# A change to a kernel

A Trainium2 kernel in raw Bass. Each change is traced through the code before it is run; then its result is given, and at the end why.

## The inputs

From the reference program:

~~~python
D_MODEL = 1024
BATCH = 1
SEQ = 256
DEPTH = 2
RET_HEADS = 4
RET_DK = 64
RET_DV = 64
RET_CHUNK = 128
ROPE_BASE = 10000.0
RWKV_HEADS = 6
RWKV_HEAD = 64
RWKV_W = RWKV_HEADS * RWKV_HEAD
DECAY_LORA = 64
AAA_LORA = 64
GATE_LORA = 128
RWKV_GN_EPS = 64e-5
GLA_HEADS = 4
GLA_DK = 48
GLA_DV = 96
GLA_GATE_LORA = 16
GLA_GATE_NORMALIZER = 16.0
GLA_CHUNK = 64
D_MIX = RET_HEADS * RET_DV + RWKV_W + GLA_HEADS * GLA_DV
PEER_HEADS = 8
PEER_NKEYS = 128
PEER_NEXPERTS = PEER_NKEYS * PEER_NKEYS
PEER_QDIM = 256
PEER_QHALF = PEER_QDIM // 2
PEER_TOPK = 16
PEER_BLOCK = 128
NORM_EPS = 1e-6
HEAD_NORM_EPS = 1e-5
RET_SIZES = (RET_HEADS * RET_DK, RET_HEADS * RET_DK, RET_HEADS * RET_DV, RET_HEADS * RET_DV)
RWKV_SIZES = (RWKV_W, RWKV_W, RWKV_W, DECAY_LORA, AAA_LORA, GATE_LORA)
GLA_SIZES = (GLA_HEADS * GLA_DK, GLA_HEADS * GLA_DK, GLA_HEADS * GLA_DV, GLA_GATE_LORA, GLA_HEADS * GLA_DV)
GROUP_SIZES = (sum(RET_SIZES), sum(RWKV_SIZES), sum(GLA_SIZES))
def setup_inputs(seed: int = 0) -> dict:
    key = jax.random.key(seed)
    ks = iter(jax.random.split(key, 32))
    nrm = lambda shape, scale: jax.random.normal(next(ks), shape, jnp.float32) * scale
    L = DEPTH
    return {
        "x": nrm((BATCH, SEQ, D_MODEL), 1.0),
        "norm_mix": 1.0 + nrm((L, D_MODEL), 0.02),
        "norm_ffn": 1.0 + nrm((L, D_MODEL), 0.02),
        "norm_final": 1.0 + nrm((D_MODEL,), 0.02),
        "w_in": nrm((L, D_MODEL, D_IN), D_MODEL ** -0.5),
        "w_out": nrm((L, D_MIX, D_MODEL), D_MIX ** -0.5),
        "rwkv_mu": jax.random.uniform(next(ks), (L, sum(RWKV_SIZES)), jnp.float32),
        "rwkv_w_up": nrm((L, DECAY_LORA, RWKV_W), 0.5 * DECAY_LORA ** -0.5),
        "rwkv_w_bias": jax.random.uniform(next(ks), (L, RWKV_W), jnp.float32, -6.0, 1.0),
        "rwkv_a_up": nrm((L, AAA_LORA, RWKV_W), AAA_LORA ** -0.5),
        "rwkv_a_bias": nrm((L, RWKV_W), 0.5),
        "rwkv_g_up": nrm((L, GATE_LORA, RWKV_W), GATE_LORA ** -0.5),
        "rwkv_k_k": 0.85 + nrm((L, RWKV_W), 0.1),
        "rwkv_k_a": 1.0 + nrm((L, RWKV_W), 0.1),
        "rwkv_r_k": nrm((L, RWKV_HEADS, RWKV_HEAD), 0.1),
        "rwkv_ln_w": 1.0 + nrm((L, RWKV_W), 0.02),
        "rwkv_ln_b": nrm((L, RWKV_W), 0.02),
        "gla_gk_up": nrm((L, GLA_GATE_LORA, GLA_HEADS * GLA_DK), GLA_GATE_LORA ** -0.5),
        "gla_gk_bias": nrm((L, GLA_HEADS * GLA_DK), 0.5),
        "gla_norm_w": 1.0 + nrm((L, GLA_HEADS * GLA_DV), 0.02),
        "peer_w_q": nrm((L, D_MODEL, PEER_HEADS * PEER_QDIM), D_MODEL ** -0.5),
        "peer_sub_keys": nrm((L, PEER_HEADS, 2, PEER_NKEYS, PEER_QHALF), PEER_QHALF ** -0.5),
        "peer_u": nrm((L, PEER_NEXPERTS, D_MODEL), D_MODEL ** -0.5),
        "peer_v": nrm((L, PEER_NEXPERTS, D_MODEL), PEER_TOPK ** -0.5),
    }
def setup_inputs(seed=0):
    import zlib
    import numpy as np
    out = dict(_drawn_inputs(seed))
    spreads = {}
    factors = {'norm_final': 9.046,
     'rwkv_ln_w': 2.903,
     'rwkv_ln_b': 3.049,
     'gla_norm_w': 2.971,
     'norm_ffn': 3.118}
    for name, (base, spread) in spreads.items():
        noise = np.random.default_rng([zlib.crc32(name.encode()), seed]).standard_normal(out[name].shape)
        drawn = base * np.exp(spread * noise) if base else spread * noise
        out[name] = __import__('jax').numpy.asarray(drawn.astype(out[name].dtype))
    for name, factor in factors.items():
        out[name] = (out[name] * factor).astype(out[name].dtype)
    return out
~~~

## The kernel

This version passes the check below. Parts that the changes do not touch are left out, as marked.

~~~python
from contextlib import ExitStack
import numpy as np
import concourse.bass as bass
from concourse import mybir
F32 = mybir.dt.float32
F32R = mybir.dt.float32r
U32 = mybir.dt.uint32
F16 = mybir.dt.float16
I32 = mybir.dt.int32
ALU = mybir.AluOpType
ACT = mybir.ActivationFunctionType
AX = mybir.AxisListType
P = 128
S = 256
NT = S // P
D = 1024
DC = D // P
# ... lines 18 to 23 left out
N_IN = 15
N_CH = 8
N_OUT = 4
OUT_CHUNKS = [0, 1, 5, 6, 7, 2, 3, 4]
N_EARLY = 5
PH, TOPK, NKEYS = 8, 16, 128
NEG = -3.0e38
N_BODY, EXP_BODY, FREE, QB = 32, 7, 9, 10
N_QUAD = S // 4
ONES = 5
LATE = 4 * QB
SCRATCH = 75
GATE_SCALE = 2.0 ** 15
D_FEW, P_MANY = (2, 6), (0, 1, 3, 4, 5, 7)
# ... lines 38 to 44 stand in the diff
NC = sum(CAND_ROWS)
XC_PIECES, SM_PIECES, ROW_PIECES = 7, 2, 3
N_PIECES = XC_PIECES + SM_PIECES + ROW_PIECES
FIRST_PIECE = 8
ROW_AT = np.concatenate([[0], np.cumsum(CAND_ROWS)[:-1]])
C_MIX, C_FFN, C_MU, C_WB, C_AB, C_KK, C_KA, C_RK, C_GB = 0, 8, 16, 27, 30, 33, 36, 39, 42
N_COLS = 44
W_WA, W_G, W_GK = 0, 384, 768
N_SMALL = 1024
K_ID, K_IOTA = 0, 128
N_CONST = 256
# ... lines 56 to 65 left out
def trunk(nc, x_in, w_in, w_out, cols, small, rows, norm_final, w_q, keys, u_t, v_t, const, xconst, out):
    with ExitStack() as ctx:
# ... lines 68 to 70 left out
        def sem(name, per_layer=True):
            s = ctx.enter_context(nc.semaphore(name))
            if per_layer:
                layer_sems.append(s)
            return s
        X = sb("x_res", [P, NT, D])
        HT = sb("h_t", [P, DC, S])
        HTH = sb("h_t_hi", [P, DC, S], F32R)
        HTL = sb("h_t_lo", [P, DC, S], F32R)
        RING = sb("w_ring", [P, 2, 2048])
        EH = sb("expert_hi", [P, 4, 512], F32R)
        EL = sb("expert_lo", [P, 4, 512], F32R)
# ... lines 83 to 94 left out
        BIG = sb("big", [P, BIGW])
        PS = ctx.enter_context(nc.psum_tensor("ps", [P, 8, 512], F32))
# ... lines 97 to 154 left out
        OT = HT
        OUTW = BIG[:, outw_at:outw_at + 2048]
# ... lines 157 to 175 left out
        DECODE = PS[:, 0:4, :].rearrange("p b n -> p (b n)").rearrange("p (m u n) -> p m u n", m=8, u=16)
# ... lines 177 to 209 left out
        var_ready, sd_ready = sem("var_ready"), sem("sd_ready")
        rot_ready, rot_done, rot_out = sem("rot_ready"), sem("rot_done"), sem("rot_out")
        score_done, score_out, ret_o, ret_o_out = sem("score_done"), sem("score_out"), sem("ret_o"), sem("ret_o_out")
        gk_done, gk_out, gln_ready = sem("gk_done"), sem("gk_out"), sem("gln_ready")
        gd_ready, ge_ready, gx_ready, gs_done, gs_out = sem("gd_ready"), sem("ge_ready"), sem("gx_ready"), sem("gs_done"), sem("gs_out")
        gla_o, gla_o_out = sem("gla_o"), sem("gla_o_out")
        gacc_zero, gacc_full = sem("gacc_zero"), sem("gacc_full")
        silu_ready, gcum_ready, sq_ready = sem("silu_ready"), sem("gcum_ready"), sem("sq_ready")
        hvar_ready, hsd_ready, hrstd_ready = sem("hvar_ready"), sem("hsd_ready"), sem("hrstd_ready")
        rwkv_affine = sem("rwkv_affine")
# ... lines 220 to 225 stand in the diff
        dve_step, act_step, pool_step = sem("dve_step"), sem("act_step"), sem("pool_step")
        gdiff_ready, gexp_ready, sel_ready, sel_done, sel_out = sem("gdiff_ready"), sem("gexp_ready"), sem("sel_ready"), sem("sel_done"), sem("sel_out")
        gate_high = sem("gate_high")
        uring = [sem("u0_landed"), sem("u1_landed")]
        u_lo_pool = sem("u_lo_pool")
        u_hi, u_lo, u_done, u_act = sem("u_hi"), sem("u_lo"), sem("u_done"), sem("u_act")
        stage1_done, ones_ready, u_mul = sem("stage1_done"), sem("ones_ready"), sem("u_mul")
        hot_eq, hot_gate, quad_done, quad_out = (sem(n) for n in ("hot_eq", "hot_gate", "quad_done", "quad_out"))
        vring = [sem("v0_landed"), sem("v1_landed")]
        v_hi, v_lo, a_hi, a_lo, v_done = sem("v_hi"), sem("v_lo"), sem("a_hi"), sem("a_lo"), sem("v_done")
        v_top, peer_out = sem("v_top"), sem("peer_out")
        final_row, y_ready, y_scaled, stored = (sem(n, False) for n in ("final_row", "y_ready", "y_scaled", "stored"))
        ring_landed = [ring0_landed, ring1_landed]
        def lows_made(i, m):
            return w_lo, 4 * i + m + 1
# ... lines 241 to 251 stand in the diff
            if few:
                return (u_lo, 2 * (j - 1) + D_FEW.index(m) + 1) if m in D_FEW else (u_lo_pool, 8 + 6 * (j - 1) + P_MANY.index(m) + 1)
            if m in D_MANY:
                return u_lo, 2 * (FREE - 1) + 6 * (j - FREE) + D_MANY.index(m) + 1
            return u_lo_pool, 8 + 6 * (FREE - 1) + 2 * (j - FREE) + P_FEW.index(m) + 1
        block = ctx.enter_context(nc.Block())
        early = layer_sems[:layer_sems.index(sc_out) + 1]
        @block.sync
        def _(sp):
            def first_loads(l):
                sp.dma_start(COLS[:, :], cols[l]).then_inc(first_landed, 16)
                sp.dma_start(RING[:, 0, :], w_in[l, 0]).then_inc(first_landed, 16)
            def second_load(l):
                sp.dma_start(RING[:, 1, :], w_in[l, 1]).then_inc(second_landed, 16)
            def param_piece(l, i):
                if i < SM_PIECES:
                    w = N_SMALL // SM_PIECES
                    s = slice(w * i, w * (i + 1))
                    dma = sp.dma_start(SM[:, s], small[l, :, s])
                elif i < SM_PIECES + XC_PIECES:
                    w = N_XCONST // XC_PIECES
                    s = slice(w * (i - SM_PIECES), w * (i - SM_PIECES + 1))
                    dma = sp.dma_start(XC[:, s], xconst[:, s])
                else:
                    w = 1152 // ROW_PIECES
                    s = slice(w * (i - SM_PIECES - XC_PIECES), w * (i - SM_PIECES - XC_PIECES + 1))
# ... lines 278 to 282 left out
            first_loads(0)
            second_load(0)
            sp.sem_inc(go, 1)
            for l in range(L):
                if l == 0:
                    for i in range(N_PIECES):
                        param_piece(0, i)
                src = ([w_in[l, g] for g in range(N_IN)] + [w_out[l, g] for g in range(N_OUT)]
                       + [w_q[l, g] for g in range(PH)])
                for n in range(2, N_RING):
# ... lines 293 to 303 stand in the diff
                    sp.wait_ge(*freed(n))
                    sp.dma_start(RING[:, i, :], u_t[l, i]).then_inc(uring[i], 16)
                def next_u(j, few):
                    for i in range(2):
                        sp.wait_ge(*u_lows_made(4 * i + 2, j - 1, few))
                        sp.wait_ge(*u_lows_made(4 * i + 3, j - 1, few))
                        sp.dma_start(RING[:, i, :], u_t[l, 2 * j + i]).then_inc(uring[i], 16)
                for i in range(2):
                    sp.wait_ge(u_lo_pool, 4 * i + 4)
                    sp.dma_start(RING[:, i, :], u_t[l, 2 + i]).then_inc(uring[i], 16)
# ... lines 314 to 320 left out
                for i in range(2):
                    sp.wait_ge(*u_lows_made(4 * i + 2, N_BODY - 1, False))
                    sp.wait_ge(*u_lows_made(4 * i + 3, N_BODY - 1, False))
                    sp.dma_start(RING[:, i, :], v_t[l, i]).then_inc(vring[i], 16)
                def next_v(j, i):
                    sp.wait_ge(v_lo, 8 * j + 4 * i - 4)
                    sp.dma_start(RING[:, i, :], v_t[l, 2 * j + i]).then_inc(vring[i], 16)
# ... lines 328 to 361 left out
        def _(pe):
            pe.wait_ge(const_landed, 16)
            def turn_h(k):
                for t in range(NT):
                    pe.wait_ge(diag_ready, NT * k + t + 1)
                    for c in range(DC):
# ... lines 368 to 371 left out
            def split_products(i, bank, k=None):
                for m in range(4):
                    pe.wait_ge(*lows_made(i, m))
                    w_hi_m = EH[:, m, :].rearrange("p (c n) -> p c n", c=4)
                    w_lo_m = EL[:, m, :].rearrange("p (c n) -> p c n", c=4)
                    o = PS[:, bank, m // 2 * 256:(m // 2 + 1) * 256]
                    for c in range(4):
                        d = 4 * (m % 2) + c
                        if k is not None and m < 2:
                            pe.wait_ge(h_lo, DC * k + d + 1)
                        pe.matmul(o, w_hi_m[:, c, :], HTH[:, d, :], start=d == 0, stop=False)
                        pe.matmul(o, w_hi_m[:, c, :], HTL[:, d, :], start=False, stop=False)
                        mm = pe.matmul(o, w_lo_m[:, c, :], HTH[:, d, :], start=False, stop=d == DC - 1)
                    mm.then_inc(w_done, 1)
            def split_rows(i, bank, half):
                for t in range(NT) if half is None else [half]:
                    o = PS[:, bank, t * 256:(t + 1) * 256]
                    for m in range(4):
                        pe.wait_ge(*lows_made(i, m))
                        w_hi_m = EH[:, m, :].rearrange("p (c n) -> p c n", c=2)
                        w_lo_m = EL[:, m, :].rearrange("p (c n) -> p c n", c=2)
                        for c in range(2):
                            d = 2 * m + c
                            h_hi, h_lo = HTH[:, d, t * P:(t + 1) * P], HTL[:, d, t * P:(t + 1) * P]
                            pe.matmul(o, h_hi, w_hi_m[:, c, :], start=d == 0, stop=False)
                            pe.matmul(o, h_hi, w_lo_m[:, c, :], start=False, stop=False)
                            mm = pe.matmul(o, h_lo, w_hi_m[:, c, :], start=False, stop=d == DC - 1)
                        if t == NT - 1:
                            mm.then_inc(w_done, 1)
            def group(g, half=None):
                if g >= 4 and half != 1:
                    pe.wait_ge(proj_out, g - 3)
                if g < N_CH:
                    split_products(g, g % 4, 0 if g == 0 else None)
                else:
                    split_rows(g, g % 4, half)
            def lora():
                pe.wait_ge(params_landed, 16 * N_PIECES * (l + 1))
                pe.wait_ge(tanh_ready, 1)
                for c in range(CT):
                    o = slice(c % 2 * 256, c % 2 * 256 + 256)
# ... lines 413 to 452 left out
            def units():
# ... lines 454 to 456 left out
                def unit(u):
                    k, h = divmod(u, NH)
                    c, r = h // 2, slice(64 * (h % 2), 64 * (h % 2) + 64)
# ... lines 460 to 467 left out
                pe.wait_ge(proj_out, N_IN)
                for u in range(12):
                    k, h = divmod(u, NH)
                    c, r = h // 2, slice(64 * (h % 2), 64 * (h % 2) + 64)
                    e = u // 2
                    for i in range(2):
                        at = slice(k * P + 64 * i, k * P + 64 * i + 64)
                        mm = pe.matmul(PS[64 * i:64 * i + 64, 2 * (u % 2), e * 64:(e + 1) * 64], AR[r, c, k, 0, 64 * i:64 * i + 64], BT[r, c, at],
# ... lines 476 to 485 left out
            tiles = [slice(0, 64), slice(64, 128)]
# ... lines 487 to 539 left out
            def chunks():
                pe.wait_ge(mix_ready, 2)
                turn_out(0, N_EARLY)
                pe.wait_ge(ot_out, 2)
# ... lines 544 to 546 left out
                def halves(h):
                    return h // 2, slice(64 * (h % 2), 64 * (h % 2) + 64)
                def x_part(k):
                    for h in range(NH):
                        c, r = halves(h)
                        mm = pe.matmul(PS[:, 4 * (h % 2), c * 64:(c + 1) * 64], MASKED[:, k * NH + h, 2, :], VTOK[:, k, h * 64:(h + 1) * 64],
                                       start=k == 0 or c == 0, stop=k == 0, skip_group_check=k == 1)
# ... lines 554 to 563 left out
                out_product(0, 1, 0)
                u_part(0)
                out_product(0, 1, 1)
                pe.wait_ge(chunk_u_out, 1)
                for h in range(NH):
                    hc = slice(h * 64, (h + 1) * 64)
# ... lines 570 to 572 left out
                for h in range(NH):
                    c, r = halves(h)
                    o, hc = PS[r, 3, c * 64:(c + 1) * 64], slice(h * 64, (h + 1) * 64)
# ... lines 576 to 579 left out
                for f in range(2):
                    out_product(1, 1, f)
                pe.wait_ge(state_out, 1)
                for h in range(NH):
                    c, r = halves(h)
                    mm = pe.matmul(PS[:, 4 * (h % 2), c * 64:(c + 1) * 64], AR[r, c, 1, 0, :], STATE[r, c, :], start=False, stop=True, skip_group_check=True)
                mm.then_inc(chunk_x, 1)
                pe.wait_ge(chunk_o_out, 1)
                for h in range(NH):
                    c, r = halves(h)
                    pe.matmul(o_bank(h), AR[r, c, 1, 1, :], STATE[r, c, :], start=c == 0, stop=False, skip_group_check=True)
                for h in range(NH):
                    pe.matmul(o_bank(h), MASKED[:, NH + h, 3, :], VTOK[:, 1, h * 64:(h + 1) * 64], start=False, stop=False, skip_group_check=True)
                u_part(1)
                out_product(2, 1, 0)
                pe.wait_ge(chunk_u_out, 2)
                for h in range(NH):
                    mm = pe.matmul(o_bank(h), MASKED[:, NH + h, 1, :], XU[:, 1, h * 64:(h + 1) * 64], start=False, stop=True, skip_group_check=True)
                mm.then_inc(chunk_o, 1)
                out_product(2, 1, 1)
                for f in range(2):
                    out_product(3, 1, f)
# ... lines 602 to 609 left out
            def scores(b, bank):
                for i in range(2):
                    r = slice(64 * i, 64 * i + 64)
# ... lines 613 to 627 left out
            def level(n, bank):
                if n:
                    pe.wait_ge(gx_ready, n)
                for t in range(NT if n < 8 else 1):
                    for h in range(GH):
                        r, b = slice(64 * (h % 2), 64 * (h % 2) + 64), h // 2
                        at = (2 * t + b) * 64
                        if n < 7:
                            for i in range(2):
                                s = slice(t * P + 64 * i, t * P + 64 * i + 64)
                                lhs, rhs = (GQK[r, 2 + b, s], GQK[r, b, s]) if n == 0 else (GX[r, n % 2, b, s], GX[r, n % 2, b, s])
                                mm = pe.matmul(PS[64 * i:64 * i + 64, bank + h % 2, at:at + 64], lhs, rhs, start=True, stop=True)
                        elif n == 7:
                            mm = pe.matmul(PS[0:64, bank + h % 2, at:at + 64], GX[r, n % 2, b, t * P:t * P + 64], GX[r, n % 2, b, t * P + 64:(t + 1) * P],
# ... lines 642 to 644 left out
                mm.then_inc(gs_done, 1)
            def gla_outputs():
                pe.wait_ge(proj_out, N_IN)
                pe.wait_ge(gacc_full, 3)
                for t in range(NT):
                    for h in range(GH):
                        o = PS[:, 1 + 2 * t, h * GDV:(h + 1) * GDV]
                        v = [ZGLA[:, j, h * GDV:(h + 1) * GDV] for j in range(NT)]
                        if t == 0:
                            mm = pe.matmul(o, GACC[:, 0, h, :], v[0], start=True, stop=True)
                        else:
# ... lines 656 to 661 stand in the diff
                        mm = pe.transpose(PS[:, 2 * t + i // 4, (i % 4) * P:(i % 4 + 1) * P], HN[:, t, c * P:(c + 1) * P], ident)
                    mm.then_inc(ot_done, 1)
            def out_product(i, t, f):
                n = N_IN + i // 2
                pe.wait_ge(*loaded(n))
                w = (OUTW if n == N_IN + 2 else RING[:, n % 2, :]).rearrange("p (c n) -> p c n", c=2)
                return pe.matmul(PS[:, 4 + 2 * t + f, :], OT[:, i, t * P:(t + 1) * P], w[:, i % 2, f * 512:(f + 1) * 512],
# ... lines 669 to 696 stand in the diff
                        if t:
                            pe.wait_ge(sc_out, m + 1)
                        pe.wait_ge(q_out, 2 * m + 2 if t == 0 else PH)
                        for i in range(4):
                            b = 4 * m + i
                            mm = pe.matmul(PS[:, m, i * P:(i + 1) * P], QT[:, b, t * P:(t + 1) * P], KEYS[:, b * P:(b + 1) * P],
                                           start=True, stop=True)
                        mm.then_inc(sc_done, 1)
            def turn_sel():
                pe.wait_ge(sel_ready, 1)
                for i, src in enumerate((I1F, I2F, GATE)):
# ... lines 708 to 710 left out
            def u_half(m, j, few):
# ... lines 712 to 724 left out
                w_hi = EH[:, m % 4, :].rearrange("p (c n) -> p c n", c=4)
                w_lo = EL[:, m % 4, :].rearrange("p (c n) -> p c n", c=4)
                o = PS[:, 4 + e % 2, 0:S]
                for c in range(4):
                    d = 4 * f + c
                    pe.matmul(o, w_hi[:, c, :], HTH[:, d, :], start=d == 0, stop=False)
                    pe.matmul(o, w_hi[:, c, :], HTL[:, d, :], start=False, stop=False)
                    mm = pe.matmul(o, w_lo[:, c, :], HTH[:, d, :], start=False, stop=d == DC - 1)
# ... lines 733 to 740 left out
            def u_and_quads(j, after):
                for m in range(8):
                    u_half(m, j, False)
                    if m in after:
                        i = after.index(m)
                        quad(i, 3 * (j - QB) + i)
            def v_half(m, j, first):
# ... lines 748 to 750 left out
                for t in range(NT):
# ... lines 752 to 754 left out
                    pe.matmul(o, a_hi_t, EH[:, m % 4, :], start=start, stop=False, skip_group_check=True)
                    pe.matmul(o, a_hi_t, EL[:, m % 4, :], start=False, stop=False, skip_group_check=True)
                    mm = pe.matmul(o, a_lo_t, EH[:, m % 4, :], start=False, stop=True, skip_group_check=True)
                mm.then_inc(v_done, 1)
            def v_ending():
                for t in range(NT):
                    for m in range(4, 8):
# ... lines 762 to 766 left out
                        pe.matmul(o, a_hi_t, EH[:, m % 4, :], start=False, stop=False, skip_group_check=True)
                        pe.matmul(o, a_hi_t, EL[:, m % 4, :], start=False, stop=False, skip_group_check=True)
                        mm = pe.matmul(o, a_lo_t, EH[:, m % 4, :], start=False, stop=True, skip_group_check=True)
# ... lines 770 to 856 left out
        def _(act):
# ... lines 858 to 871 left out
            def h_split(col, k):
                for c in range(DC):
                    if c % 2 == 0:
                        act.wait_ge(h_turned, 4 * k + c // 2 + 1)
                    act.activation(HTH[:, c, :], PS[:, 4 - 4 * k + c // 2, c % 2 * S:(c % 2 + 1) * S], ACT.Identity, scale=COLS[:, col + c:col + c + 1]).then_inc(h_hi, 1)
            def landed(i):
                n = SPLIT[i]
                if n == 1:
                    act.wait_ge(second_landed, 16 * l + 16)
                else:
# ... lines 882 to 888 stand in the diff
                    w_high(i, m)
            def first_split(m):
                act.copy(EH[:, m, :], RING[:, 0, m * 512:(m + 1) * 512]).then_inc(w_hi, 1)
            def w_split_in(g):
                w_split(g)
            def evac_group(g):
                act.wait_ge(*group_done(g))
                ps = PS[:, g % 4, :].rearrange("p (b n) -> p b n", b=2)
                if g < 6:
                    if g == 0:
# ... lines 899 to 901 left out
                    ins = act.copy(RAW[:, g % 2, :, 1:257], ps)
                elif g == 6:
                    ins = act.mul(GQK[:, 0:2, :], ps, float(GDK) ** -0.5)
                elif g == 7:
                    ins = act.copy(GQK[:, 2:4, :], ps)
                elif g < 12:
                    ins = act.copy(ZRET[:, :, (g - 8) * 256:(g - 7) * 256], ps)
                else:
                    ins = act.copy(ZGLA[:, :, (g - 12) * 256:(g - 11) * 256], ps)
                ins.then_inc(proj_out, 1)
            def u_split(m, j, first):
                if m % 4 == 0:
                    act.wait_ge(uring[m // 4], 16 * (j + 1))
                if first and m < 4:
                    act.wait_ge(w_done, 4 * len(SPLIT) - 3 + m)
                else:
                    act.wait_ge(u_done, 8 * j + m - 3)
                act.copy(EH[:, m % 4, :], RING[:, m // 4, (m % 4) * 512:(m % 4 + 1) * 512]).then_inc(u_hi, 1)
# ... lines 920 to 933 left out
            def ones(at, n):
                act.activation(ACTS[:, at, :], KONST[:, 0:1].unsqueeze(2).broadcast_to([P, n, S]), ACT.Identity, bias=1.0, scale=0.0).then_inc(ones_ready, 1)
# ... lines 936 to 975 left out
            def v_split(m, j, first):
# ... lines 977 to 982 left out
                act.copy(EH[:, m % 4, :], RING[:, m // 4, (m % 4) * 512:(m % 4 + 1) * 512]).then_inc(v_hi, 1)
            def a_split(e, j, first):
# ... lines 985 to 991 left out
                act.copy(AH[:, e % 2, :], ACTS[:, 4 * j + e, :]).then_inc(a_hi, 1)
# ... lines 993 to 1000 left out
            for l in range(L):
# ... lines 1002 to 1006 left out
                def gates_of_decay():
                    for c in range(CT):
                        o = slice(c % 2 * 256, c % 2 * 256 + 256)
# ... lines 1010 to 1053 left out
                for i in range(NT):
                    act.wait_ge(gg_done, i + 1)
                    act.copy(GG[:, i, :], PS[:, 6 + i, 0:390]).then_inc(gg_out, 1)
# ... lines 1057 to 1059 left out
                for i in range(NT):
                    act.wait_ge(vtok_done, i + 1)
                    act.copy(VTOK[:, i, :], PS[:, 4 + i, 0:384]).then_inc(vtok_out, 1)
# ... lines 1063 to 1075 left out
                act.copy(TI[:, :, :], EYEB.unsqueeze(1).broadcast_to([P, 12, 64])).then_inc(eye_ready, 1)
                act.activation(GACC[64:128, 0:2, :, 0:64], EYEB[64:128].unsqueeze(1).unsqueeze(1).broadcast_to([64, NT, GH, 64]), ACT.Identity, scale=0.0).then_inc(gacc_full, 1)
                w_split_in(12)
                for t in range(NT):
                    act.wait_ge(rot_done, t + 1)
                    act.copy(QKT[:, :, t * P:(t + 1) * P], PS[:, 6 + t, :].rearrange("p (b n) -> p b n", b=4)).then_inc(rot_out, 1)
# ... lines 1082 to 1084 left out
                act.copy(TB[:, :, :], EYEB.unsqueeze(1).broadcast_to([P, 12, 64])).then_inc(eye_ready, 1)
# ... lines 1086 to 1091 left out
                act.copy(HN[:, :, 0:256], PS[:, 6:8, 0:256]).then_inc(ret_o_out, 1)
                level_exp(8)
                act.wait_ge(gs_out, 7)
                act.copy(GACC[0:64, 0:2, :, 0:64], GAC[0:64]).then_inc(gacc_full, 1)
                act.copy(GACC[64:128, 0:2, :, 64:128], GAC[64:128]).then_inc(gacc_full, 1)
# ... lines 1097 to 1099 left out
                for t in range(NT):
                    act.wait_ge(gla_o, t + 1)
                    act.copy(HN[:, t, 640:1024], PS[:, 1 + 2 * t, 0:384]).then_inc(gla_o_out, 1)
# ... lines 1103 to 1111 left out
                act.wait_ge(proj_out, N_IN)
                act.activation(ZRET[:, :, 768:1024], ZRET[:, :, 768:1024], ACT.Silu).then_inc(silu_ready, 1)
                act.activation(ZGLA[:, :, 384:768], ZGLA[:, :, 384:768], ACT.Silu).then_inc(silu_ready, 1)
                for i in range(2):
                    act.wait_ge(bk_done, i + 1)
                    act.copy((BTOK, KTOK)[i], PS[:, 4 + i, 0:384]).then_inc(bk_out, 1)
                act.wait_ge(hvar_ready, 1)
                act.activation(STAT[:, 80:96], STAT[:, 64:80], ACT.Sqrt).then_inc(hsd_ready, 1)
                act.wait_ge(z_out, 10)
                act.copy(TT[0:64, :, 0:64], TB[0:64, :, :]).then_inc(tt_full, 1)
                act.copy(TT[64:128, :, 64:128], TB[64:128, :, :]).then_inc(tt_full, 1)
                for t in range(NT):
# ... lines 1124 to 1150 stand in the diff
                            u_split(m, 0, True)
                    for m in range(4):
                        act.wait_ge(sc_done, 4 * t + m + 1)
                        act.copy(SC[:, 16 * t + 4 * m:16 * t + 4 * m + 4, :], PS[:, m, :].rearrange("p (b n) -> p b n", b=4)).then_inc(sc_out, 1)
                u_body(0)
                act.sem_inc(passed, 1)
                with act.Fori(1, EXP_BODY - 1) as j:
                    u_body(j)
                    ones(bass.ds(LATE - ONES + ONES * j, ONES), ONES)
                for e in range(4):
                    u_pair(e, EXP_BODY - 1)
                    u_gelu(e, EXP_BODY - 1)
                    if e == 1:
                        ones(slice(LATE + ONES * (EXP_BODY - 2), LATE + ONES * (EXP_BODY - 1)), ONES)
# ... lines 1165 to 1167 left out
                ones(slice(LATE - ONES + ONES * EXP_BODY, SCRATCH), SCRATCH - LATE + ONES - ONES * EXP_BODY)
                act.wait_ge(stage1_done, 1)
                for e in range(4):
                    u_pair(e, FREE - 1)
                    u_gelu(e, FREE - 1)
                    if e < 3:
                        ones(slice(SCRATCH + 8 * e, SCRATCH + 8 * e + 8), 8)
                pair = IDXQ[:, :, :].rearrange("p q (m t) -> p m q t", m=2)
                def index_rows(i):
                    act.wait_ge(sel_done, i + 1)
                    act.copy(pair[:, 1 - i], PS[:, i, 0:S].rearrange("p (q t) -> p q t", t=4)).then_inc(sel_out, 1)
# ... lines 1179 to 1184 left out
                act.copy(IOTAH, iota).then_inc(sel_out, 1)
# ... lines 1186 to 1190 left out
                act.copy(GATET[:, :], GATEH).then_inc(sel_out, 1)
# ... lines 1192 to 1231 left out
        def _(dve):
# ... lines 1233 to 1246 left out
                dve.reciprocal(STAT[:, m + 2:m + 3], STAT[:, m:m + 1]).then_inc(rstd_turned, 1)
                dve.wait_ge(rstd_turned, NT * k + t + 1)
            def scaled_diagonal(k, t):
                m = 8 * k + 4 + t
                inverse_norm(k, t)
                dve.tensor_scalar(DIAG[:, t, :], ident, STAT[:, m + 2:m + 3], None, ALU.mult).then_inc(diag_ready, 1)
            def h_lows(col, k):
                for c in range(DC):
                    dve.wait_ge(h_hi, DC * k + 2 * (c // 2) + 2)
                    dve.scalar_tensor_tensor(HTL[:, c, :], PS[:, 4 - 4 * k + c // 2, c % 2 * S:(c % 2 + 1) * S], COLS[:, col + c:col + c + 1],
# ... lines 1257 to 1263 stand in the diff
            def mix(g):
                dve.wait_ge(proj_out, g + 1)
                r = RAW[:, g % 2, :, :]
                link(dve.tensor_tensor(TMP[:, 0:2, :], r[:, :, 0:256], r[:, :, 1:257], ALU.subtract))
                for b in range(2):
                    n = 2 * g + b
                    if n < 11:
                        ins = dve.scalar_tensor_tensor(FM[:, n, :], TMP[:, b, :], COLS[:, C_MU + n:C_MU + n + 1], r[:, b, 1:257], ALU.mult, ALU.add)
                    else:
                        ins = dve.tensor_copy(FM[:, n, :], r[:, b, 1:257])
# ... lines 1274 to 1296 left out
            def keys_scaled():
                for c in range(CT):
                    ins = dve.tensor_scalar(KT[:, c, :], SIGA[:, c, 1, :], 1.0, col(C_KA, c), ALU.subtract, ALU.mult)
# ... lines 1300 to 1311 left out
            def rows_of_a():
                dve.wait_ge(exp_ready, 1)
                for c in range(CT):
                    for k in range(NT):
                        s = slice(k * P, (k + 1) * P)
# ... lines 1317 to 1330 left out
            def gla_gates():
                dve.wait_ge(gln_ready, 1)
                link(dve.scalar_tensor_tensor(GX[:, 0, :, :], GB[:, :, :], 0.0, GE[:, 0, :, :], ALU.min, ALU.subtract))
# ... lines 1334 to 1337 left out
            def rwkv_units():
                mask2 = XC[:, X_MASK2:X_MASK2 + 256].unsqueeze(1).broadcast_to([P, 2, 256])
                halves = [slice(k * NH, (k + 1) * NH) for k in range(NT)]
                tiles = [slice(0, 64), slice(64, 128)]
# ... lines 1342 to 1408 left out
            def rwkv_out():
# ... lines 1410 to 1415 left out
                for t in range(NT):
                    o = O[:, t, :].rearrange("p (h n) -> p h n", h=NH)
                    ins = dve.tensor_tensor(o, o, STAT[:, 32 + 6 * t:38 + 6 * t].unsqueeze(2).broadcast_to([P, NH, 64]), ALU.subtract)
# ... lines 1419 to 1432 left out
            def rotate(t):
# ... lines 1434 to 1440 left out
                link(dve.tensor_tensor(ROT[:, t, :, 0, :], ROT[:, t, :, 0, :], tmp, ALU.subtract))
# ... lines 1442 to 1468 left out
            def final_products(t, f):
                s = slice(f * 512, (f + 1) * 512)
# ... lines 1471 to 1484 left out
            def topk():
# ... lines 1486 to 1540 left out
                link(dve.tensor_tensor(GATE[:, :, :], TOPV[:, :, :], TOPV[:, :, 0:1].broadcast_to([P, 16, 16]), ALU.subtract))
                dve.sem_inc(gdiff_ready, 1)
                at = DECODE[:, 7, :, :]
                dve.tensor_copy(PICK[:, :, :], ROWKEY[:, :, 0:1].broadcast_to([P, 16, 16]))
                link(dve.tensor_copy(at, POS[:, :, :].bitcast(U32)))
# ... lines 1546 to 1552 left out
                for i in range(1, 17):
                    if i < 16:
                        counted(dve.tensor_scalar(DECODE[:, i % 7, :, :], at, float(ROW_AT[i]), None, ALU.is_ge))
# ... lines 1556 to 1562 left out
                counted(dve.scalar_tensor_tensor(COLN[:, :, :], at, 128.0, PICK[:, :, :], ALU.mult, ALU.subtract))
                counted(dve.tensor_copy(PICKI[:, :, :].bitcast(I32), PICK[:, :, :]))
                all_but(0)
                counted(dve.tensor_copy(at, COLN[:, :, :]))
# ... lines 1567 to 1569 left out
                for i in range(1, 17):
                    if i < 16:
                        counted(dve.tensor_scalar(DECODE[:, i % 7, :, :], at, 128.0 * (i - 1), None, ALU.is_gt))
# ... lines 1573 to 1585 left out
            def u_lows(m, j):
                dve.wait_ge(u_hi, 8 * j + m + 1)
                dve.tensor_tensor(EL[:, m % 4, :], RING[:, m // 4, (m % 4) * 512:(m % 4 + 1) * 512], EH[:, m % 4, :].bitcast(F32), ALU.subtract).then_inc(u_lo, 1)
            def v_lows(m, j):
                dve.wait_ge(v_hi, 8 * j + m + 1)
                dve.tensor_tensor(EL[:, m % 4, :], RING[:, m // 4, (m % 4) * 512:(m % 4 + 1) * 512], EH[:, m % 4, :].bitcast(F32), ALU.subtract).then_inc(v_lo, 1)
            def a_lows(e, j):
                dve.wait_ge(a_hi, 4 * j + e + 1)
                dve.tensor_tensor(AL[:, e % 2, :], ACTS[:, 4 * j + e, :], AH[:, e % 2, :].bitcast(F32), ALU.subtract).then_inc(a_lo, 1)
# ... lines 1595 to 1644 left out
            w_lows(0)
            dve.wait_ge(rows_made, 2 * TOPK)
            for l in range(L):
# ... lines 1648 to 1650 left out
                w_lows(1)
                dve.wait_ge(go, l + 1)
                for g in range(4):
                    if g:
                        w_lows(g + 1)
                    mix(g)
                scans()
                w_lows(5)
# ... lines 1659 to 1661 left out
                w_lows(6)
# ... lines 1663 to 1665 left out
                w_lows(7)
# ... lines 1667 to 1669 left out
                w_lows(8)
                gla_gates()
                columns_of_b()
                w_lows(9)
                w_lows(10)
# ... lines 1675 to 1679 left out
                w_lows(11)
                rotate(1)
                level(2, 4)
                w_lows(12)
                level(3, 4)
                decayed(0, 6)
                level(4, 4)
                decayed(1, 6)
                w_lows(13)
                level(5, 4)
                level(6, 4)
                w_lows(14)
                level(7, 4)
                level(8, 4)
                rwkv_units()
                rwkv_chunks()
# ... lines 1696 to 1712 stand in the diff
                gates()
                few_lows(2 * (FREE - 1) - few_made[0])
                for m in D_MANY:
                    u_lows(m, FREE)
                dve.sem_inc(u_mul, 2)
                dve.sem_inc(quad_out, 3)
                dve.wait_ge(sel_out, 4)
                dve.scalar_tensor_tensor(GATEL[:, :], PS[:, 2, 0:S], GATE_SCALE, GATET[:, :], ALU.mult, ALU.subtract).then_inc(sel_out, 1)
                for i in range(3):
                    hots(i, i, True)
# ... lines 1723 to 1738 left out
                for t in range(NT):
                    for f in range(2):
# ... lines 1741 to 1748 left out
                        elif t == 1:
                            w_low(0, f)
# ... lines 1751 to 1756 left out
                if l < L - 1:
                    for m in range(2, 4):
                        w_low(0, m)
                    dve.sem_inc(arrived, 1)
        @block.gpsimd
        def _(pool):
            pool.wait_ge(const_landed, 16)
            def u_lows(m, j):
                pool.wait_ge(u_hi, 8 * j + m + 1)
                pool.tensor_tensor(EL[:, m % 4, :], RING[:, m // 4, (m % 4) * 512:(m % 4 + 1) * 512], EH[:, m % 4, :].bitcast(F32), ALU.subtract).then_inc(u_lo_pool, 1)
# ... lines 1767 to 1773 left out
            def level_gates(n):
# ... lines 1775 to 1777 left out
                pool.tensor_tensor(E[:, :, 0, :], ref, B[:, :, 0, :], ALU.subtract)
                pool.tensor_tensor(E[:, :, 1, :], B[:, :, 1, :], ref, ALU.subtract).then_inc(gd_ready, 1)
# ... lines 1780 to 1787 left out
            def finish_heads(dst, heads, w, at, gate):
                for t in range(NT):
                    d = dst[:, t, :].rearrange("p (h n) -> p h n", h=heads)
                    link(pool.tensor_tensor(d, d, STAT[:, at + heads * t:at + heads * (t + 1)].unsqueeze(2).broadcast_to([P, heads, w]), ALU.mult))
# ... lines 1792 to 1795 left out
            for l in range(L):
# ... lines 1797 to 1817 left out
                for t in range(NT):
                    link(pool.tensor_tensor(HN[:, t, 640:1024], HN[:, t, 640:1024], ROWS[:, 768:1152], ALU.mult))
                pool.sem_inc(mix_ready, 1)
                for t in range(NT):
                    link(pool.tensor_tensor(GBIAS[:, t, :].rearrange("p (h n) -> p h n", h=NH), VTOK[:, t, :].rearrange("p (h n) -> p h n", h=NH),
                                            GG[:, t, 384:390].unsqueeze(2).broadcast_to([P, NH, 64]), ALU.mult))
                for t in range(NT):
                    link(pool.tensor_tensor(GBIAS[:, t, :], GBIAS[:, t, :], ROWS[:, 384:768], ALU.add))
                for t in range(NT):
                    link(pool.tensor_tensor(GBIAS[:, t, :], GBIAS[:, t, :], GG[:, t, 0:384], ALU.mult))
# ... lines 1828 to 1833 stand in the diff
                with pool.Fori(1, FREE) as j:
                    for m in P_MANY:
                        u_lows(m, j)
                pool.wait_ge(sel_ready, 1)
                pool.memset(ACTS[:, STAGE1:128, :], 1.0).then_inc(ones_ready, 1)
                for m in P_FEW:
                    u_lows(m, FREE)
                with pool.Fori(QB, N_BODY) as j:
                    for m in P_FEW:
                        u_lows(m, j)
# ... lines 1844 to 1873 left out
def lay_out(a):
    f = np.float32
    def chunked(w):
        g = w.shape[2] // GC
        return np.ascontiguousarray(w.reshape(L, DC, P, g, GC).transpose(0, 3, 2, 1, 4)).reshape(L, g, P, DC * GC)
    def by_channels(w):
        return np.ascontiguousarray(w.reshape(L, -1, P, DC, 2, P).transpose(0, 1, 2, 4, 3, 5)).reshape(L, -1, P, DC * GC)
# ... lines 1881 to 1891 left out
    w_out = a["w_out"].reshape(L, DC, P, D)[:, OUT_CHUNKS].reshape(L, N_OUT, 2, P, D)
# ... lines 1893 to 1907 left out
    u_t = a["peer_u"].reshape(L, P, 64, 2, DC, P).transpose(0, 2, 5, 3, 4, 1)
# ... lines 1909 to 1923 left out
~~~

## The check

Each version is built for the chip and then run in the instruction-level simulator with its race detector on. The run must end, and the outputs must be finite and agree with the reference within bounds. A version can fail by a data race, a semaphore race, a deadlock, NaN or inf, wrong values, a read of memory that it has not written, or a refusal by the build. The simulator fills memory that was never written with NaN and refuses most reads of bytes that still belong to an earlier tile.

## Change 1, to the kernel above

~~~diff
--- before.py
+++ after.py
@@ -38,7 +38,9 @@
 D_MANY, P_FEW = (0, 1, 2, 4, 5, 6), (3, 7)
 Q_LOAD = N_IN + N_OUT
 N_RING = Q_LOAD + PH
-SPLIT = [*range(N_IN), *range(Q_LOAD, N_RING)]
+OUT_SPLIT = N_IN + 2
+SPLIT = [*range(N_IN), *range(OUT_SPLIT, N_RING)]
+Q_AT = SPLIT.index(Q_LOAD)
 LOG_DECAY_SCALE = -float(np.exp(-0.5))
 NORM_EPS, HEAD_EPS, GN_EPS = 1e-6, 1e-5, 64e-5
 CAND_ROWS = [TOPK // (i + 1) for i in range(TOPK)]
@@ -220,6 +222,7 @@
         mix_ready, rwkv_ready = sem("mix_ready"), sem("rwkv_ready")
         ot_done, ot_out = sem("ot_done"), sem("ot_out")
         res_done, res_out = sem("res_done"), sem("res_out")
+        out_hi, out_hi_late, out_lo, out_lo_pool = sem("out_hi"), sem("out_hi_late"), sem("out_lo"), sem("out_lo_pool")
         w_hi, w_lo, w_done = sem("w_hi"), sem("w_lo"), sem("w_done")
         q_out, sc_done, sc_out = sem("q_out"), sem("sc_done"), sem("sc_out")
         passed, arrived = sem("passed"), sem("layer_arrived")
@@ -241,11 +244,13 @@
         def freed(n):
             if n in SPLIT:
                 return lows_made(SPLIT.index(n), 3)
-            return res_done, (1, 2, 3, 7)[n - N_IN]
+            return res_done, n - N_IN + 1
         def loaded(n):
-            if n == N_IN + 2:
+            if n == OUT_SPLIT:
                 return outw_landed, 16
-            return ring_landed[n % 2], 16 * (n // 2 - (n % 2 and n > N_IN + 2))
+            return ring_landed[n % 2], 16 * (n // 2 - (n % 2 and n > OUT_SPLIT))
+        def whole_block(n):
+            return OUTW if n == OUT_SPLIT else RING[:, n % 2, :]
         def group_done(n):
             return w_done, 4 * SPLIT.index(n) + 4
         def u_lows_made(m, j, few):
@@ -293,11 +298,11 @@
                     if n == Q_LOAD:
                         sp.wait_ge(ot_done, 2 * NT)
                         sp.dma_start(KEYS, keys[l]).then_inc(keys_landed, 16)
-                    if n == N_IN + 2:
+                    if n == OUT_SPLIT:
                         sp.wait_ge(sq_ready, 1)
                         sp.dma_start(OUTW, src[n]).then_inc(outw_landed, 16)
                         continue
-                    sp.wait_ge(*freed(n - 2))
+                    sp.wait_ge(*freed(N_IN if n == Q_LOAD else n - 2))
                     sp.dma_start(RING[:, n % 2, :], src[n]).then_inc(ring_landed[n % 2], 16)
                 for n in (N_RING - 2, N_RING - 1):
                     i = n % 2
@@ -656,6 +661,22 @@
                             pe.matmul(o, GACC[:, 2, h, :], v[0], start=True, stop=False)
                             mm = pe.matmul(o, GACC[:, 1, h, :], v[1], start=False, stop=True)
                     mm.then_inc(gla_o, 1)
+            def out_split(i, t, f):
+                n, m = N_IN + i // 2, 2 * (i % 2) + f
+                g = SPLIT.index(n)
+                pe.wait_ge(*lows_made(g, m))
+                if i < N_EARLY:
+                    pe.wait_ge(out_lo_pool, 1)
+                else:
+                    pe.wait_ge(out_lo, t + 1)
+                o = PS[:, 4 + 2 * t + f, :]
+                hi, lo = HTH[:, i, t * P:(t + 1) * P], HTL[:, i, t * P:(t + 1) * P]
+                pe.matmul(o, hi, EH[:, m, :], start=False, stop=False, skip_group_check=True)
+                pe.matmul(o, hi, EL[:, m, :], start=False, stop=False, skip_group_check=True)
+                mm = pe.matmul(o, lo, EH[:, m, :], start=False, stop=i == DC - 1, skip_group_check=True)
+                if t == NT - 1:
+                    mm.then_inc(w_done, 1)
+                return mm
             def turn_out(first, last):
                 for t in range(NT):
                     for i, c in enumerate(OUT_CHUNKS[first:last]):
@@ -669,28 +690,28 @@
                                  start=i == 0, stop=i == DC - 1, skip_group_check=True)
             def project_out():
                 pe.wait_ge(chunk_o_out, 2)
-                for i in range(N_EARLY):
-                    for t in range(NT if i >= 4 else 1):
-                        for f in range(2):
-                            mm = out_product(i, t, f)
+                for i in range(4):
+                    for f in range(2):
+                        mm = out_product(i, 0, f)
                     if i in (1, 3):
                         mm.then_inc(res_done, 1)
+                for f in range(2):
+                    out_split(4, 0, f)
                 pe.wait_ge(rwkv_ready, 1)
                 turn_out(N_EARLY, DC)
-                pe.wait_ge(ot_out, 4)
-                for t in range(NT):
-                    for f in range(2):
-                        mm = out_product(5, t, f)
-                mm.then_inc(res_done, 1)
-                for t in range(NT):
-                    for f in range(2):
-                        out_product(6, t, f)
-                        out_product(7, t, f).then_inc(res_done, 1)
+                for f in range(2):
+                    out_split(4, 1, f)
+                for i in range(5, DC):
+                    for t in range(NT):
+                        for f in range(2):
+                            mm = out_split(i, t, f)
+                            if i == DC - 1 and t == 0:
+                                mm.then_inc(res_done, 1)
             def queries():
                 for g in range(PH):
                     if g >= 4:
                         pe.wait_ge(q_out, g - 3)
-                    split_products(N_IN + g, 4 + g % 4, 1 if g == 0 else None)
+                    split_products(Q_AT + g, 4 + g % 4, 1 if g == 0 else None)
                 pe.wait_ge(keys_landed, 16)
                 for t in range(NT):
                     for m in range(4):
@@ -882,7 +903,7 @@
                     act.wait_ge(*loaded(n))
             def w_high(i, m):
                 act.wait_ge(w_done, 4 * i - 3 + m)
-                act.copy(EH[:, m, :], RING[:, SPLIT[i] % 2, m * 512:(m + 1) * 512]).then_inc(w_hi, 1)
+                act.copy(EH[:, m, :], whole_block(SPLIT[i])[:, m * 512:(m + 1) * 512]).then_inc(w_hi, 1)
             def w_split(i):
                 landed(i)
                 for m in range(4):
@@ -1124,27 +1145,31 @@
                     act.wait_ge(ot_done, t + 1)
                     act.copy(OT[:, 0:4, t * P:(t + 1) * P], PS[:, 2 * t, :].rearrange("p (c n) -> p c n", c=4))
                     act.copy(OT[:, 4, t * P:(t + 1) * P], PS[:, 2 * t + 1, 0:P]).then_inc(ot_out, 1)
+                act.wait_ge(ot_out, 2)
+                act.copy(HTH[:, 4, :], OT[:, 4, :]).then_inc(out_hi, 1)
+                w_split(SPLIT.index(OUT_SPLIT))
                 act.wait_ge(var_ready, 1)
                 act.activation(STAT[:, 44:56], STAT[:, 32:44], ACT.Sqrt).then_inc(sd_ready, 1)
                 for t in range(NT):
                     act.wait_ge(ot_done, NT + t + 1)
-                    act.copy(OT[:, N_EARLY:DC, t * P:(t + 1) * P], PS[:, 2 * t, 0:384].rearrange("p (c n) -> p c n", c=3)).then_inc(ot_out, 1)
+                    act.copy(HTH[:, N_EARLY:DC, t * P:(t + 1) * P], PS[:, 2 * t, 0:384].rearrange("p (c n) -> p c n", c=3)).then_inc(out_hi_late, 1)
+                w_split(SPLIT.index(OUT_SPLIT + 1))
                 for t in range(NT):
                     for f in range(2):
                         act.wait_ge(res_out, 2 * t + f + 1)
                         squares(1, t, f)
                     root(1, t)
                     if t == 0:
-                        landed(N_IN)
+                        landed(Q_AT)
                     for m in range(2 * t, 2 * t + 2):
-                        w_high(N_IN, m)
+                        w_high(Q_AT, m)
                 h_split(C_FFN, 1)
-                w_split(N_IN + 1)
+                w_split(Q_AT + 1)
                 for g in range(PH):
                     act.wait_ge(*group_done(Q_LOAD + g))
                     act.copy(QT[:, 2 * g:2 * g + 2, :], PS[:, 4 + g % 4, :].rearrange("p (b n) -> p b n", b=2)).then_inc(q_out, 1)
                     if g + 2 < PH:
-                        w_split(N_IN + g + 2)
+                        w_split(Q_AT + g + 2)
                 for t in range(NT):
                     if t == NT - 1:
                         for m in range(4):
@@ -1257,7 +1282,7 @@
                                              HTH[:, c, :].bitcast(F32), ALU.mult, ALU.subtract).then_inc(h_lo, 1)
             def w_low(i, m):
                 dve.wait_ge(w_hi, 4 * i + m + 1)
-                dve.tensor_tensor(EL[:, m, :], RING[:, SPLIT[i] % 2, m * 512:(m + 1) * 512], EH[:, m, :].bitcast(F32), ALU.subtract).then_inc(w_lo, 1)
+                dve.tensor_tensor(EL[:, m, :], whole_block(SPLIT[i])[:, m * 512:(m + 1) * 512], EH[:, m, :].bitcast(F32), ALU.subtract).then_inc(w_lo, 1)
             def w_lows(i):
                 for m in range(4):
                     w_low(i, m)
@@ -1696,17 +1721,27 @@
                 rwkv_out()
                 dve.sem_inc(rwkv_ready, 1)
                 for t in range(NT):
+                    dve.wait_ge(out_hi_late, t + 1)
+                    at = slice(t * P, (t + 1) * P)
+                    dve.tensor_tensor(HTL[:, N_EARLY:DC, at], PS[:, 2 * t, 0:384].rearrange("p (c n) -> p c n", c=3), HTH[:, N_EARLY:DC, at].bitcast(F32),
+                                      ALU.subtract).then_inc(out_lo, 1)
+                dve.wait_ge(*lows_made(SPLIT.index(OUT_SPLIT), 3))
+                w_lows(SPLIT.index(OUT_SPLIT + 1))
+                for t in range(NT):
                     for f in range(2):
-                        dve.wait_ge(res_done, 4 + 2 * t + f)
+                        if t == 0:
+                            dve.wait_ge(res_done, 3 + f)
+                        else:
+                            dve.wait_ge(w_done, 4 * Q_AT - 1 + f)
                         xs = X[:, t, f * 512:(f + 1) * 512]
                         dve.tensor_tensor(xs, xs, PS[:, 4 + 2 * t + f, :], ALU.add).then_inc(res_out, 1)
                         if t == 1:
-                            w_low(N_IN, f)
+                            w_low(Q_AT, f)
                     scaled_diagonal(1, t)
                 for m in range(2, 4):
-                    w_low(N_IN, m)
+                    w_low(Q_AT, m)
                 h_lows(C_FFN, 1)
-                for i in range(N_IN + 1, len(SPLIT)):
+                for i in range(Q_AT + 1, len(SPLIT)):
                     w_lows(i)
                 topk()
                 dve.sem_inc(passed, 1)
@@ -1828,6 +1863,13 @@
                 for t in range(NT):
                     link(pool.tensor_tensor(GG[:, t, 0:384], GG[:, t, 0:384], ROWS[:, 0:384], ALU.mult))
                 pool.sem_inc(rwkv_affine, 1)
+                pool.wait_ge(out_hi, 1)
+                pool.tensor_tensor(HTL[:, 4, :], OT[:, 4, :], HTH[:, 4, :].bitcast(F32), ALU.subtract).then_inc(out_lo_pool, 1)
+                i = SPLIT.index(OUT_SPLIT)
+                for m in range(4):
+                    pool.wait_ge(w_hi, 4 * i + m + 1)
+                    s = slice(m * 512, (m + 1) * 512)
+                    pool.tensor_tensor(EL[:, m, :], OUTW[:, s], EH[:, m, :].bitcast(F32), ALU.subtract).then_inc(w_lo, 1)
                 for m in range(8):
                     u_lows(m, 0)
                 pool.sem_inc(passed, 1)
~~~

### Trace

1. Hunks in order.
   - Constants: `OUT_SPLIT` = 17; `SPLIT` gains blocks 17 and 18; `Q_AT`.
   - Four new per-layer semaphores.
   - `freed`, `loaded`, `whole_block`; the SP wait for block 19.
   - PE: `out_split` and `project_out` (PS banks 4 to 7, HTH, HTL, EH, EL, `w_done`, `res_done`); `queries` index.
   - Act: `w_high` source, `HTH[:, 4]`, two more splits, late chunks into HTH instead of OT, `Q_AT` indices.
   - DVE: `w_low` source, HTL lows of chunks 5 to 7, block 18 lows, residual waits.
   - Pool: lows of chunk 4 and of block 17.

2. Numbers. N_IN = 15, Q_LOAD = 19, N_RING = 27. SPLIT is 0..14, then 17..26, 25 entries. Index 15 is block 17, 16 is block 18, and Q_AT = 17 is block 19. Does `w_done` still reach what `u_split` waits for, `4 * len(SPLIT) - 3 + m` = 97..100? Groups 0..14 give 60, the out splits must give 8, the queries 32, so the total needed is 100. The 8 are counted in step 4.

3. Ring loads.
   - Block 15 goes to slot 1 after w_lo 56, and 16 to slot 0 after w_lo 60.
   - Block 17 goes to OUTW.
   - Block 18 goes to slot 0 and waits `freed(16)` = res_done 2, incremented after i = 3 of t = 0. The t = 1 products of i = 0..3 were issued earlier in `chunks`, and matmuls complete in program order.
   - Block 19 goes to slot 1 and waits `freed(15)` = res_done 1, after i = 1. This is right, as slot 1 held block 15.
   - Block 20 waits w_lo 68, the last low of block 18.
   - Landed values: block 18 waits 16*9, and slot 0 has had 2, 4, ..., 18, nine loads. Block 19 waits 16*(9-1) = 128, and slot 1 has had 3..15 and 19, eight loads. They agree.

4. Increments in `project_out`.
   - `out_split(4, 0, f)` increments nothing. `out_split(4, 1, f)` gives w_done 61, 62.
   - i = 5 gives 63, 64 at t = 1; i = 6 gives 65, 66; i = 7 gives 67, 68. The total is 8, which closes step 2.
   - `i == DC - 1 and t == 0` gives res_done 3, 4, on instructions that carry no w_done increment.
   - DVE waits res_done 3 + f for banks 4, 5, and w_done `4 * Q_AT - 1 + f` = 67, 68 for banks 6, 7. Each is the final product of its bank. PE writes only the other banks meanwhile, so no collision arises.

5. Weight halves. `m = 2 * (i % 2) + f` gives column m*512, which equals (i%2)*1024 + f*512 of the two-row block. Activation chunk i is partition block i, as in `out_product`. Output is [128, 512] fp32, one bank. `start=False` continues the groups opened by `out_product(0, ...)`: t = 1 in `chunks`, t = 0 in `project_out`.

6. EH/EL reuse.
   - Block 17: `w_high(15, m)` waits w_done 57..60, group 14 finished with slot m.
   - Block 18: waits 61..64. Slot 0 was last read by `out_split(4, 1, 0)` = 61, and slot 2 by `out_split(5, 1, 0)` = 63.
   - Block 19: waits 65..68, the matching reads of i = 6 and 7.
   - Lows follow highs through w_hi 61.., 65.., 69.., so EL inherits the order.

7. Could two engines incrementing `w_lo` make an ambiguous wait? Pool adds 61..64 after w_hi 61 and up. Act reaches that split only after `ot_out` 2, hence after ot_done, issued by PE after group 14 had waited w_lo 60. So all DVE increments are in before Pool's first. DVE adds 65 only after `dve.wait_ge(*lows_made(SPLIT.index(OUT_SPLIT), 3))` = 64. The increments form one chain, and every wait has a single way to be met.

8. Chunk 4 data. Act writes `OT[:, 4]` and waits `ot_out` 2 on its own queue, then writes `HTH[:, 4, :]`, out_hi 1. Pool waits that and writes HTL chunk 4, out_lo_pool 1; PE waits it. The previous HTH readers are groups 0..14, complete before ot_done. Pool operands are all SBUF, legal, and each core handles its own partitions.

9. Late chunks. `turn_out(5, 8)` writes banks 0 and 2 and brings ot_done to 3, 4. Act copies bank 2t to HTH and increments out_hi_late t + 1; DVE then reads bank 2t. For t = 0 DVE reads bank 0 while Act may read bank 2: different banks. DVE has one PSUM input and one SBUF input, legal. PE waits out_lo t + 1.
   The removed `pe.wait_ge(ot_out, 4)` guarded OT chunks 5 to 7, which these printed lines no longer read. Banks 0 to 3 are next written by `turn_h(1)`, behind diag_ready, which DVE makes after its own reads; Act's reads precede those.

10. Deadlock question, the tightest loop.
    - PE at `out_split(4, 0, 0)` needs w_lo 61 from Pool, which needs w_hi 61 from Act, which needs outw_landed and w_done 57. None of that awaits rwkv_ready. The unseen increment of `sq_ready` is assumed before `var_ready`; the lines are left out.
    - Act then serves var_ready/sd_ready, so DVE can finish `rwkv_out` and give rwkv_ready. PE transposes, Act copies, DVE gives out_lo 1, 2 before it blocks on 64.
    - Act's `w_high(16, 2)` needs w_done 63, needing w_lo 63 (Pool) and out_lo 2: both available.
    - `w_high(17, 0)` follows res_out 2 and block 19. DVE's `w_low(17, 0)` waits w_hi 69, made by Act in its t = 0 trip. `scaled_diagonal(1, 0)` needs only root(1, 0), before that split. No cycle appears.

11. Later writers. `h_split(C_FFN, 1)` overwrites HTH after h_turned, issued by PE behind all out splits, and PE had waited both low semaphores, so Pool and DVE reads are over. KEYS loads after ot_done 4 as before; block 17 in OUTW was then still to be read in the earlier code too. QT writes follow the queries. The new semaphores sit before `sc_out`, so they fall in `early`, and their waits precede Pool's and DVE's `passed`.

12. Could some view laid over HTH, HTL, EH or EL be live in the RWKV phase? Most views are in omitted lines, and of the printed ones `OT = HT`, `OUTW` and `DECODE` lie over none of these four. This cannot be decided from them.

13. Accuracy: three products of a hi/lo split, as in the projections; the missing lo·lo term is tiny.

14. Weighing: no fault was found. The riskiest new access is Pool's write of EL with increments on `w_lo`, closed by DVE's wait for 64 and by Act's wait on w_done 57 to 60. The remaining risk is unseen aliasing and the place of `sq_ready`. The forecast is that the version passes.

Verdict before the run: it passes the check (chance of passing: 80 in 100).

### Result

The version passed the check. It also gave the right result on a Trainium2 chip.

## Why change 1 passed

A near version failed with a semaphore race:

~~~text
SemaphoreRace: DVE (I-10085) increments semaphore 202:w_lo from 64 to 65 and is not ordered after PE (I-2653)'s wait for it >= 63, which can be met by Pool (I-12507) (incremented it to 63) and also by this update: on hardware the wait may pass after either.
~~~

From that version to this one:

~~~diff
--- before.py
+++ after.py
@@ -1726,4 +1726,5 @@
                     dve.tensor_tensor(HTL[:, N_EARLY:DC, at], PS[:, 2 * t, 0:384].rearrange("p (c n) -> p c n", c=3), HTH[:, N_EARLY:DC, at].bitcast(F32),
                                       ALU.subtract).then_inc(out_lo, 1)
+                dve.wait_ge(*lows_made(SPLIT.index(OUT_SPLIT), 3))
                 w_lows(SPLIT.index(OUT_SPLIT + 1))
                 for t in range(NT):
~~~

The easiest place to break is the `w_lo` counter, which now has two incrementing engines. Pool makes the lows of block 17 and takes it from 60 to 64. DVE makes those of block 18, 65 to 68. PE waits for exact steps: `out_split(5, 0, 0)` has g = 15, m = 2 and waits for 63.

DVE's first low of block 18 itself waits only for `w_hi` 65. Act's `w_high` gives that after `w_done` 61, from `out_split(4, 1, 0)`. Before that product PE had waited only for 61 and 62. So nothing there orders DVE's increment after PE's wait for 63, or after Pool's 63 and 64.

The near version lacks only `dve.wait_ge(*lows_made(SPLIT.index(OUT_SPLIT), 3))`. Its message names that pair: DVE's 64 to 65 against PE's wait for >= 63, which Pool also meets. On hardware a DVE increment could stand in for a Pool one, so PE might read an EL quarter not yet written (not run on a chip).

With the line, DVE starts after 64, when each PE wait up to 64 is already met by Pool. The rule is that a wait must not be meetable by an uncounted increment that is ordered neither after the wait nor after the increments that the wait counted. The other handover, DVE's 60 before Pool's 61, runs through PE's wait for 60 and Act's `w_hi` 61.

The trace in hindsight. The forecast was right, and for the real cause. Step 7 decided it: it quoted the DVE wait and gave 64 as the handover, but did not show the race without it, which runs through `w_done` 61.

Step 8 is false in "The previous HTH readers are groups 0..14": DVE's `h_lows` reads HTH too. Those reads are ordered earlier, since PE waits for `h_lo` in `split_products`. The recounted values 56, 60, 68, 100, 128, 144 and `w_done` 57 to 68 hold.

Step 12 (views over HTH, HTL, EH, EL) and step 10's place of `sq_ready` rested on left-out lines. The simulator run shows no fault from either in this version, and the chip result was right.

To carry over. When part of a counted semaphore's increments moves to a second engine, check at each handover that the new incrementer is ordered after the other's last value, by a wait for it or through a chain of other waits, or else after each wait that its increments could meet uncounted, because a data dependency on an earlier quarter does not order it after the later ones.
